# A change to a kernel

A Trainium2 kernel in raw Bass. Each change is traced through the code before it is run; then its result is given, and at the end why.

## The inputs

From the reference program:

~~~python
D_MODEL = 1024
BATCH = 1
SEQ = 1024
DEPTH = 1
MIX_WIDTH = D_MODEL
SB_HEADS = 8
SB_HEAD_DIM = 64
SB_WIDTH = SB_HEADS * SB_HEAD_DIM
SB_SCALE = SB_HEAD_DIM ** -0.5
MLA_HEADS = 4
QK_NOPE = 128
QK_ROPE = 64
V_DIM = 128
Q_LORA = 256
KV_LORA = 128
MLA_WIDTH = MLA_HEADS * V_DIM
MLA_SCALE = (QK_NOPE + QK_ROPE) ** -0.5
ROPE_BASE = 10000.0
IN_COLS = 3 * SB_WIDTH + Q_LORA + KV_LORA + QK_ROPE
D_FF = 4 * D_MODEL
BLOCK_Q = 128
NORM_EPS = 1e-6
_first_inputs = first_inputs
_narrow_inputs = first_inputs
MEM_LEN = 256
BRANCH_WIDTH = 512
N_BRANCHES = 5
GDN_HEADS = 4
GDN_HEAD_DIM = 128
GDN_CONV = 4
GDN_CHUNK = 64
CONF_WIDTH = 31
SWA_Q_HEADS = 8
SWA_KV_HEADS = 2
SWA_HEAD_DIM = 64
WINDOW = 128
REL_BUCKETS = 32
REL_MAX_DIST = 128
LRU_BLOCKS = 8
LRU_BLOCK_W = BRANCH_WIDTH // LRU_BLOCKS
LRU_CONV = 4
LRU_C = 8.0
XATTN_HEADS = 4
XATTN_HEAD_DIM = BRANCH_WIDTH // XATTN_HEADS
IN_COLS_2 = sum(SPLIT_SIZES)
_first_inputs_2 = second_inputs
def setup_inputs(seed=0):
    out = dict(first_inputs(seed))
    for name, value in second_inputs(seed + 1).items():
        if name != "x":
            out[name + "_2"] = value
    return out
def setup_inputs(seed=0):
    import zlib
    import numpy as np
    out = dict(_drawn_inputs(seed))
    spreads = {}
    factors = {'g_pre_2': 3.256,
     'g_post_2': 6.338,
     'b_in_2': 7.649,
     'a_log_2': 3.627,
     'a_dt_bias_2': 2.75,
     'a_norm_g_2': 26.596,
     'b_dw_b_2': 2.77,
     'b_ln_g_2': 29.917,
     'b_ln_b_2': 32.864,
     'c_sinks_2': 200.0,
     'rel_bias_2': 200.0,
     'd_conv_b_2': 62.376,
     'd_w_a_2': 64.0,
     'd_b_a_2': 64.0,
     'd_w_x_2': 64.0,
     'd_b_x_2': 42.896,
     'd_lambda_2': 56.408,
     'g_mem_2': 4.809,
     'd_conv_w_2': 8.0}
    for name, (base, spread) in spreads.items():
        noise = np.random.default_rng([zlib.crc32(name.encode()), seed]).standard_normal(out[name].shape)
        drawn = base * np.exp(spread * noise) if base else spread * noise
        out[name] = __import__('jax').numpy.asarray(drawn.astype(out[name].dtype))
    for name, factor in factors.items():
        out[name] = (out[name] * factor).astype(out[name].dtype)
    return out
~~~

## The kernel

This version passes the check below. Parts that the changes do not touch are left out, as marked.

~~~python
from collections import namedtuple
from contextlib import ExitStack, contextmanager
from math import pi
import numpy as np
import concourse.bass as bass
from concourse import mybir
F32 = mybir.dt.float32
I32 = mybir.dt.int32
F32R = mybir.dt.float32r
ALU = mybir.AluOpType
ACT = mybir.ActivationFunctionType
AX = mybir.AxisListType
P = 128
S = 1024
NB = S // P
D = 1024
DC = D // P
HALF = 512
# ... lines 19 to 21 left out
MLA_H, NOPE, ROPE = 4, 128, 64
# ... lines 23 to 45 left out
def constants():
# ... lines 47 to 60 left out
    half = ROPE // 2
    c[:, C_FREQ] = (10000.0 ** (-(np.arange(P) % half) / half)).astype(np.float32)
    c[:, C_SGN] = np.where(np.arange(P) % ROPE < half, -1, 1)
# ... lines 64 to 94 left out
class Mem:
    def __init__(self, nc):
        self.nc = nc
        self.base = nc.sbuf_base + (-nc.sbuf_base) % 32
        self.ps = nc.alloc_psum_tensor("psum", [P, 8, HALF], F32)[:, :, :]
# ... lines 100 to 109 left out
    def at(self, name, column, dtype, *shape):
        t = self.nc.alloc_sbuf_tensor_at(f"{name}_{self.nc.next_id()}", [P] + list(shape), dtype,
# ... lines 112 to 240 left out
def halves(v):
    return [v[:, h * HALF:(h + 1) * HALF] for h in range(2)]
# ... lines 243 to 262 left out
class Rounds:
    def __init__(self, start, pace):
        self.rounds = [(i, g, kb, P * max(0, kb - 4 * g)) for i in range(SB_H // 2) for g in range(2)
                       for kb in range(4 * g + 3, -1, -1)]
# ... lines 267 to 269 left out
        for _, _, _, c0 in self.rounds:
            self.at.append(self.at[-1] + pace * (0.3 + 0.7 * (HALF - c0) / HALF))
# ... lines 272 to 278 left out
    def ended(self, u):
        return sum(self.ends(v) for v in range(u))
    def sums(self, u):
        return sum(self.steps(v) for v in range(u + 1))
    def steps(self, u):
        _, g, kb, c0 = self.rounds[u]
        return 0 if kb == 0 else 1 if self.begins(u) or kb < 4 * g else 2
# ... lines 286 to 291 left out
def front_phase(nc, m, d):
# ... lines 293 to 302 left out
    m.clear(top=A_RES, end=A_SPLIT)
    x = m.res
    low, res = m.take(5, S), m.take(3, S)
    qr = m.at("q_rope", A_RES, F32, 4, S)
    vm = m.at("v_latent", A_RES + 4 * S, F32, NB, BW)
    xn = m.split
    m.clear(top=A_SPLIT, end=A_WORK)
    normed_at = m.top
    normed = m.take_split("low", 3, S)
    tab, qn, kr, pr, pt = m.take(2, S), m.take(4, S), m.take(S), m.take(S), m.take(S)
    mo_last = m.take(S)
    kn_parts = m.at("k_low", normed_at, F32, 2, S), m.at("k_high", normed_at + 3 * S, F32, 2, S)
    kv_parts = m.at("o_a", normed_at + 2 * S, F32, S), m.at("o_b", normed_at + 5 * S, F32, S)
    def kn(h):
        return kn_parts[h // 2][:, h % 2]
    m.clear(top=A_Y, end=A_T)
    sq, total, plain = m.take(2, HALF), m.take(2, HALF), m.take(2, HALF)
    m.clear(top=A_T)
    pos, ang, turns, red, table = m.take(QUARTER), m.take(QUARTER), m.take(QUARTER), m.take(2, QUARTER), m.take(3, QUARTER)
    pos_i = turns
    m.clear(top=A_Y, end=A_T)
    q, k, v = m.take(2, S), m.take(2, S), m.take(2, NB, P)
    soft, run, aw = m.take(3, 2, HALF), m.take(2, 2, HALF), m.take(2, 2, HALF)
    so_three = m.take(3, S)
    ao = Split(m.at("attended_hi", A_Y, F32R, DC, S), m.at("attended_lo", A_Y + DC * S, F32R, DC, S))
# ... lines 328 to 333 stand in the diff
    nm, rs, ri = (small[:, j] for j in range(3))
    so = [so_three[:, j] for j in range(3)] + [so_last]
    mo = [kv_parts[0], kv_parts[1], mo_last, tab[:, 0]]
    lsq = [res[:, 0], res[:, 1]]
    lroot = res[:, 2]
    z_ps = [m.ps[:, 2 * s:2 * s + 2, :] for s in range(2)]
    o_ps = m.ps[:, 4]
    gp = [m.ps[:, 5], m.ps[:, 6]]
    s_ps = m.ps[:, 5:7, :].rearrange("p a f -> p (a f)")
    l_ps = m.ps[:, 7]
    pace = Pace((0, 25.0), (2, 37.0), (4, 52.0), (len(units), 235.0))
    plan = Rounds(104.0, 9.0)
    U, per_pair = plan.n, plan.per_pair
    T_LOW = pace(len(units)) + 2.0
# ... lines 348 to 359 stand in the diff
               "squared", "gathered", "added", "summed", "logged", "rooted", "scaled", "hi_done", "lo_even", "lo_odd",
               "weights_a", "weights_b", "w_hi", "w_lo", "unit_done", "unit_kept", "stored_a", "stored_b", "stored_c", "v_turned",
               "v_kept", "v_out", "kr_in",
               "staged_a", "staged_b", "z_done", "low_done", "exp_done", "ln_done", "sp_ready",
               "sum_ready", "arg_ready", "a_ready", "av_done", "o_kept",
               "tab_in", "lat_squared", "lat_added", "lat_summed", "lat_logged", "lat_rooted", "lat_scaled",
               "lat_hi", "lat_lo", "k_turned", "k_rope", "product_done", "kept", "q_turned", "q_rope",
               "s_first", "s_done", "max_done", "negated", "p_ready", "inverted", "diagonal", "t_done", "t_low", "t_high", "l_done", "l_copied",
               "l_kept", "out_squared", "out_added", "out_summed", "out_logged", "out_rooted", "out_scaled", "out_hi", "out_lo") as (
            block, params_in, levels_in, x_a, x_b, x_c, x_d, pos_in, reduced, sines, signed, tables_out,
            squared, gathered, added, summed, logged, rooted, scaled, hi_done, lo_even, lo_odd,
            weights_a, weights_b, w_hi, w_lo, unit_done, unit_kept, stored_a, stored_b, stored_c, v_turned,
            v_kept, v_out, kr_in,
            staged_a, staged_b, z_done, low_done, exp_done, ln_done, sp_ready,
            sum_ready, arg_ready, a_ready, av_done, o_kept,
            tab_in, lat_squared, lat_added, lat_summed, lat_logged, lat_rooted, lat_scaled,
            lat_hi, lat_lo, k_turned, k_rope, product_done, kept, q_turned, q_rope,
            s_first, s_done, max_done, negated, p_ready, inverted, diagonal, t_done, t_low, t_high, l_done, l_copied,
            l_kept, out_squared, out_added, out_summed, out_logged, out_rooted, out_scaled, out_hi, out_lo):
        staged, landed, stored, x_in = (staged_a, staged_b), (weights_a, weights_b), (stored_a, stored_b, stored_c), (x_a, x_b, x_c, x_d)
        def slot_free(n):
            if n - 2 < N_IN1:
                return unit_done, max(unit_at(n - 2, 0), unit_at(n - 2, 1)) + 1
            return product_done, {0: 8, 1: 16, 2: 32}[n - 2 - N_IN1]
# ... lines 384 to 390 left out
        def stores_before(r):
            return sum(t % 3 == r % 3 and FRONT[j][0] in "qk" for t, j in enumerate(held[:r]))
        @block.sync
        def _(sp):
            def inputs():
# ... lines 396 to 400 left out
                for h in range(2):
                    yield -8.0 + 3.0 * h
                    cut = slice(h * HALF, (h + 1) * HALF)
# ... lines 404 to 443 left out
            def values_out():
                for i in range(SB_H // 2):
                    yield pair_ready(i) + 1.0
                    sp.wait_ge(v_kept, 2 * i + 2)
                    sp.dma_start(d["v_sb"][i], vt.rearrange("p (b f) -> p b f", b=NB)).then_inc(v_out, 16)
            def latent():
# ... lines 450 to 452 left out
                for part in range(2):
                    for half in range(2):
                        sp.dma_start(low[64 * half:64 * half + 64, 3 + part], res[64 * part:64 * part + 64, turn(j) % 3]).then_inc(kr_in, 16)
# ... lines 456 to 461 left out
        def _(pe):
# ... lines 463 to 518 left out
            def scores_of(u):
                i, g, kb, c0 = plan.rounds[u]
# ... lines 521 to 525 left out
                for e in range(2):
                    rows = slice(64 * e, 64 * e + 64)
                    mm = pe.matmul(z_ps[u % 2][:, e, c0:HALF], k[rows, s, kb * P:(kb + 1) * P],
                                   q[rows, s, g * HALF + c0:(g + 1) * HALF], start=True, stop=True, skip_group_check=True)
                if kb >= 4 * g:
# ... lines 531 to 534 left out
            def sums_of(u):
                i, g, kb, c0 = plan.rounds[u]
                pe.wait_ge(sp_ready, u + 1)
                for e in range(2):
                    mm = pe.matmul(z_ps[u % 2][:, e, c0:HALF], m.c(C_NGEQ), soft[:, u % 3, e, c0:HALF], start=False, stop=True,
                                   skip_group_check=True)
                if not plan.begins(u):
                    c1 = plan.rounds[u - 1][3]
                    pe.wait_ge(sum_ready, plan.sums(u - 1))
                    for e in range(2):
                        mm = pe.matmul(z_ps[u % 2][:, e, c1:HALF], m.c(C_NONE), run[:, (u - 1) % 2, e, c1:HALF],
                                       start=False, stop=True, skip_group_check=True)
                mm.then_inc(arg_ready, 1)
            def values_of(u):
                i, g, kb, c0 = plan.rounds[u]
# ... lines 550 to 552 left out
                for e in range(2):
                    mm = pe.matmul(o_ps[64 * e:64 * e + 64, c0:HALF], v[:, i % 2, kb, 64 * e:64 * e + 64],
                                   aw[:, u % 2, e, c0:HALF], start=plan.begins(u), stop=plan.ends(u), skip_group_check=True)
                mm.then_inc(av_done, 1)
            def latent():
# ... lines 558 to 569 left out
                for n in range(N):
# ... lines 571 to 575 left out
                    if n == 0:
                        pe.wait_ge(lat_lo, 2)
                        pe.wait_ge(lat_logged, 2)
                        pe.wait_ge(v_kept, SB_H)
                    if n == 16:
                        pe.wait_ge(lat_lo, 3)
                    if n >= 3:
                        pe.wait_ge(kept, n - 2)
                    out = m.ps[:, 5 + n % 3]
                    if kind in ("qn", "qr"):
                        for c in range(2):
                            at = slice((2 * j + c) * P, (2 * j + c + 1) * P)
                            hi, lo, source = ws.hi[:, s, at], ws.lo[:, s, at], normed[:, c]
                            pe.matmul(out, hi, halves(source.hi)[h], start=c == 0, stop=False)
                            pe.matmul(out, hi, halves(source.lo)[h], start=False, stop=False)
                            mm = pe.matmul(out, lo, halves(source.hi)[h], start=False, stop=c == 1)
                    elif kind == "kn":
                        at, source = slice(j * P, (j + 1) * P), normed[:, 2]
                        pe.matmul(out, ws.hi[:, s, at], halves(source.hi)[h], start=True, stop=False)
                        pe.matmul(out, ws.hi[:, s, at], halves(source.lo)[h], start=False, stop=False)
                        mm = pe.matmul(out, ws.lo[:, s, at], halves(source.hi)[h], start=False, stop=True)
                    else:
                        mm = three_passes(pe, out, normed[:, 2, j * P:(j + 1) * P], ws[:, s, HALF:S], True, True)
                    mm.then_inc(product_done, 1)
# ... lines 600 to 606 stand in the diff
                            pe.wait_ge(k_rope, 1)
                        else:
                            pe.wait_ge(t_low, t)
                            if wide(t - 1):
                                pe.wait_ge(t_high, wide(t - 1))
                        n = (b + 1) * P
                        rows = slice(64 * (h % 2), 64 * (h % 2) + 64)
                        for c in range(0, n, HALF):
                            w = min(HALF, n - c)
                            pe.matmul(s_ps[:, c:c + w], qn[:, h, b * P:(b + 1) * P], kn(h)[:, c:c + w], start=True, stop=False)
                            mm = pe.matmul(s_ps[:, c:c + w], qr[rows, h // 2, b * P:(b + 1) * P], kr[rows, c:c + w],
                                           start=False, stop=True)
                            if c + w < n:
                                mm.then_inc(s_first, 1)
                        mm = pe.matmul(s_ps[:, b * P:(b + 1) * P], m.c(C_ID), m.c(C_NCAUSAL), start=False, stop=True,
                                       skip_group_check=True)
                        mm.then_inc(s_done, 1)
                    if t >= 1:
                        yield step_at[t] + 0.1
                        w = t - 1
                        pe.wait_ge(t_low, t)
                        if wide(w):
                            pe.wait_ge(t_high, wide(w))
# ... lines 630 to 638 stand in the diff
                        pe.wait_ge(p_ready, t + 1)
                        for kb in range(b + 1):
                            mm = pe.transpose(s_ps[:, kb * P:(kb + 1) * P], pr[:, kb * P:(kb + 1) * P], m.c(C_ID))
                        mm.then_inc(t_done, 1)
            def outputs():
                for n in range(4):
                    yield t_out[n] + 3.5
                    pe.wait_ge(out_added, 3 * n + 3)
                    if n == 0:
                        pe.wait_ge(a_ready, U)
                    pe.matmul(m.ps[:, n], m.c(C_ONE), osum, start=True, stop=True).then_inc(out_summed, 1)
            woven(norm(), stick(), latent(), outputs(), values(), gemm())
        @block.scalar
        def _(act):
            act.preload_act_table_set(LN_EXP)
            def tables():
                yield 26.0
                act.wait_ge(reduced, 17)
                for j in range(2):
                    act.activation(table[:, j], red[:, j], ACT.Sin).then_inc(sines, 1)
                act.preload_act_table_set(LN_EXP)
            def norm():
                for h in range(2):
                    for j in range(DC):
# ... lines 663 to 728 left out
            def stick():
                for u in range(U + 1):
                    if u >= 1:
# ... lines 732 to 737 left out
                        act.activation(aw[:, w % 2, :, c0:HALF], z_ps[w % 2][:, :, c0:HALF], ACT.Exp).then_inc(a_ready, 1)
                    if u < U:
                        c0 = plan.rounds[u][3]
                        yield plan.time(u, 0.3)
                        part = soft[:, u % 3, :, c0:HALF]
# ... lines 743 to 746 left out
            def latent():
                yield T_LOW + 1.0
                act.wait_ge(unit_kept, len(units))
                for r in range(3):
                    act.wait_ge(stored[r], 16 * sum(t % 3 == r and FRONT[j][0] in "qk" for t, j in enumerate(held)))
# ... lines 752 to 769 left out
                act.wait_ge(lat_summed, 2)
                act.activation(lroot, s_ps, ACT.Ln, bias=m.c(C_EPS, 1), scale=1.0 / KV_LORA).then_inc(lat_logged, 1)
                act.wait_ge(lat_logged, 2)
                act.activation(lroot, lroot, ACT.Exp, scale=-0.5).then_inc(lat_rooted, 1)
                yield T_LOW + 19.0
                act.wait_ge(lat_scaled, 3)
                act.activation(normed.hi[:, 2], low[:, 2], ACT.Copy).then_inc(lat_hi, 1)
                for n in range(N):
                    yield gemm_at + n * gemm_pace + 1.8
                    kind, j, h = latent_unit(n)
                    act.wait_ge(product_done, n + 1)
                    if n == 8:
                        act.wait_ge(lat_lo, 3)
                        act.wait_ge(k_rope, 1)
                    if n == 16:
                        act.wait_ge(product_done, 16)
                    if kind == "qn":
                        to = halves(qn[:, j])[h]
                    elif kind == "qr":
                        to = halves(qr[:, j])[h]
                    elif kind == "kn":
                        to = halves(kn(j))[h]
                    else:
                        to = vm[:, j]
                    act.activation(to, m.ps[:, 5 + n % 3], ACT.Copy).then_inc(kept, 1)
# ... lines 795 to 801 stand in the diff
                                   scale=MLA_SCALE, accum_out=rs[:, t:t + 1]).then_inc(p_ready, 1)
                    yield step_at[t] + 0.8 * (step_at[t + 1] - step_at[t])
                    act.wait_ge(t_done, t + 1)
                    if t >= 1:
                        act.wait_ge(l_done, t)
                    w = min(n, HALF)
                    act.activation(pt[:, 0:w], s_ps[:, 0:w], ACT.Copy).then_inc(t_low, 1)
            def outputs():
                for n, (kind, half) in enumerate(OUT):
                    source = so if kind == "sb" else mo
                    for j in range(4):
                        yield t_out[n] + 0.7 * j
# ... lines 814 to 820 stand in the diff
                            act.wait_ge(out_added, 3 * n + j - 2 if j >= 3 else 3 * n + 1 if j == 2 else 3 * n)
                        act.activation(osq[j % 2], halves(source[j])[half], ACT.Square).then_inc(out_squared, 1)
                    yield t_out[n] + 4.6
                    act.wait_ge(out_summed, n + 1)
                    act.activation(osum, m.ps[:, n], ACT.Ln, bias=m.c(C_EPS, 1), scale=1.0 / BW).then_inc(out_logged, 1)
                    act.wait_ge(out_logged, n + 1)
                    act.activation(osum, osum, ACT.Exp, scale=-0.5).then_inc(out_rooted, 1)
                    for j in range(4):
                        yield t_out[n] + 7.0 + 0.8 * j
                        act.wait_ge(out_scaled, 4 * n + j + 1)
                        if n == 0 and j == 0:
                            act.wait_ge(av_done, U)
                        act.activation(halves(ao.hi[:, 4 * (kind == "mla") + j])[half], halves(source[j])[half], ACT.Copy).then_inc(out_hi, 1)
            woven(norm(), norm_roots(), tables(), stick(), latent(), outputs(), values(), gemm(), weights())
        @block.gpsimd
        def _(pool):
            def norm():
                for h in range(2):
                    for j in range(1, DC, 2):
                        yield t_norm1[h] + 6.7 + 1.2 * j
                        pool.wait_ge(hi_done, h * DC + j + 1)
                        pool.tensor_tensor(halves(xn.lo[:, j])[h], plain[:, j % 2], halves(xn.hi[:, j])[h].bitcast(F32),
                                           ALU.subtract).then_inc(lo_odd, 1)
            def weights():
                for n in range(len(slots)):
# ... lines 846 to 850 left out
            def stick():
                for u in range(U):
# ... lines 853 to 855 left out
                    i, g, kb, c0 = plan.rounds[u]
# ... lines 857 to 860 left out
                    if plan.begins(u):
                        pool.tensor_copy(new[:, :, c0:HALF], part[:, :, c0:HALF]).then_inc(sum_ready, 1)
# ... lines 863 to 865 left out
                    pool.tensor_tensor(new[:, :, c1:HALF], old[:, :, c1:HALF], part[:, :, c1:HALF], ALU.add).then_inc(sum_ready, 1)
# ... lines 867 to 870 left out
        def _(dve):
# ... lines 872 to 925 left out
            def stick():
                for u in range(U):
                    i, g, kb, c0 = plan.rounds[u]
                    part, z = soft[:, u % 3, :, c0:HALF], z_ps[u % 2][:, :, c0:HALF]
# ... lines 930 to 943 left out
            def keep(u):
                i, g, kb, c0 = plan.rounds[u]
                dve.wait_ge(av_done, u + 1)
                dve.tensor_copy(so[i][:, g * HALF:(g + 1) * HALF], o_ps).then_inc(o_kept, 1)
            def latent():
# ... lines 949 to 956 left out
                dve.wait_ge(k_turned, 2)
                dve.tensor_tensor(kr, kr, low[:, 4], ALU.add).then_inc(k_rope, 1)
                yield T_LOW + 11.0
                dve.wait_ge(lat_rooted, 1)
                for c in range(2):
                    dve.scalar_tensor_tensor(low[:, c], low[:, c], m.p("q_a_g", c), lroot, ALU.mult, ALU.mult).then_inc(lat_scaled, 1)
                yield T_LOW + 15.0
                for c in range(2):
                    dve.wait_ge(lat_hi, c + 1)
                    dve.tensor_tensor(normed.lo[:, c], low[:, c], normed.hi[:, c].bitcast(F32), ALU.subtract).then_inc(lat_lo, 1)
                yield T_LOW + 17.5
                dve.wait_ge(lat_rooted, 2)
                dve.scalar_tensor_tensor(low[:, 2], low[:, 2], m.p("kv_a_g"), lroot, ALU.mult, ALU.mult).then_inc(lat_scaled, 1)
                yield T_LOW + 20.5
                dve.wait_ge(lat_hi, 3)
                dve.tensor_tensor(normed.lo[:, 2], low[:, 2], normed.hi[:, 2].bitcast(F32), ALU.subtract).then_inc(lat_lo, 1)
                yield gemm_at + 16 * gemm_pace + 2.0
                dve.wait_ge(kept, 16)
                for j in range(2):
                    dve.tensor_tensor(qr[:, j], qr[:, j], tab[:, 0], ALU.mult).then_inc(q_turned, 1)
                    dve.tensor_tensor(qr[:, 2 + j], qr[:, 2 + j], tab[:, 1], ALU.mult).then_inc(q_turned, 1)
                yield gemm_at + 22 * gemm_pace
                for j in range(2):
                    dve.wait_ge(q_turned, 2 * j + 2)
# ... lines 981 to 987 stand in the diff
                            dve.tensor_reduce(peak[:, t, 0:1], s_ps[:, 0:HALF], AX.X, ALU.max).then_inc(max_done, 1)
                            yield step_at[t] + 0.22 * (step_at[t + 1] - step_at[t])
                            dve.wait_ge(s_done, t + 1)
                            dve.tensor_reduce(peak[:, t, 1:2], s_ps[:, HALF:n], AX.X, ALU.max).then_inc(max_done, 1)
                            dve.wait_ge(max_done, t + 1 + wide(t))
                            dve.tensor_scalar(nm[:, t:t + 1], peak[:, t, 0:1], peak[:, t, 1:2], -MLA_SCALE, ALU.max, ALU.mult).then_inc(negated, 1)
                        else:
# ... lines 995 to 1006 stand in the diff
                        dve.wait_ge(l_copied, t)
                        dve.tensor_tensor(to, to, l_ps[:, P:2 * P], ALU.mult).then_inc(l_kept, 1)
                    if t < T:
                        yield step_at[t] + 0.5 * (step_at[t + 1] - step_at[t])
                        dve.wait_ge(p_ready, t + 1)
                        dve.reciprocal(ri[:, t:t + 1], rs[:, t:t + 1]).then_inc(inverted, 1)
                        dve.wait_ge(inverted, t + 1)
                        dve.tensor_scalar(dg[:, t % 2], m.c(C_ID), ri[:, t:t + 1], None, ALU.mult).then_inc(diagonal, 1)
                        if n > HALF:
                            yield step_at[t] + 0.8 * (step_at[t + 1] - step_at[t])
                            dve.wait_ge(t_done, t + 1)
                            dve.wait_ge(l_done, t)
                            dve.tensor_copy(pt[:, HALF:n], s_ps[:, HALF:n]).then_inc(t_high, 1)
            def outputs():
                for n, (kind, half) in enumerate(OUT):
                    source, gain = (so, m.p("sb_g", 0, 4)) if kind == "sb" else (mo, m.p("mla_g", 0, 4))
                    for j in range(1, 4):
                        yield t_out[n] + 0.7 * j + 0.8
                        dve.wait_ge(out_squared, 4 * n + j + 1)
                        if j >= 2:
                            dve.wait_ge(out_added, 3 * n + j - 1)
                        elif n >= 1:
                            dve.wait_ge(out_scaled, 4 * n)
                        dve.tensor_tensor(osum, osq[0] if j == 1 else osum, osq[j % 2], ALU.add).then_inc(out_added, 1)
                    for j in range(4):
                        yield t_out[n] + 6.2 + 0.8 * j
                        dve.wait_ge(out_rooted, n + 1)
                        part = halves(source[j])[half]
                        dve.scalar_tensor_tensor(part, part, gain[:, j:j + 1], osum, ALU.mult, ALU.mult).then_inc(out_scaled, 1)
                    for j in range(4):
                        yield t_out[n] + 9.5 + 0.8 * j
                        to = 4 * (kind == "mla") + j
# ... lines 1039 to 1041 left out
                        dve.tensor_tensor(halves(ao.lo[:, to])[half], halves(source[j])[half], halves(ao.hi[:, to])[half].bitcast(F32),
# ... lines 1043 to 1047 left out
def wide(column):
    return column.unsqueeze(2).to_broadcast([P, 4, P])
# ... lines 1050 to 1057 left out
SWA_ORDER = [2 * (2 * g + t) + half for g in range(2) for half in range(2) for t in range(2)]
# ... lines 1059 to 1069 left out
Unit = namedtuple("Unit", "kind tile half slot begins kc at")
class Stream:
    def __init__(self, order):
        self.slots, self.units = [], []
        for j in order:
            if j == "ab":
                for h in range(2):
                    self.units.append(Unit("ab", 0, h, None, h == 0, DC, 0))
# ... lines 1078 to 1089 left out
    def add(self, kind, tile):
        self.slots.append((kind, tile))
        slot, kc = len(self.slots) - 1, BT if kind == "br" else DC
        for t in range(DC // kc):
            for h in range(2):
                self.units.append(Unit(kind, tile + t, h, slot, t == 0 and h == 0, kc, t * kc))
    def kept_by_dve(self, n):
        return sum(u.kind == "br" for u in self.units[:n])
# ... lines 1098 to 1106 left out
    def index(self, kind, tile, half=1):
        return next(n for n, u in enumerate(self.units) if (u.kind, u.tile, u.half) == (kind, tile, half))
IN2_ORDER = (list(range(12, 16)) + list(range(12)) + ["ab", 16, 17, 28, 29, 18, 19, 24, 25, 26, 27, 20, 21, 30, 31, 32, 33, 22, 23]
             + list(range(34, 54)))
# ... lines 1111 to 1131 left out
def mixer_phase(nc, m, d):
# ... lines 1133 to 1148 left out
    ab, ab_raw, ab_w = m.take(NB, 8), m.take(DC, 8), m.take_split("ab", DC, 8)
    sx, se, sw, sw2, sacc, sea = (m.take(NB * 4 + 4) for _ in range(6))
# ... lines 1151 to 1178 left out
    pb, ib, sb = [m.ps[:, n] for n in (2, 3)], [m.ps[:, n] for n in (4, 5)], [m.ps[:, n] for n in (6, 7)]
# ... lines 1180 to 1184 left out
    U = 3 * NB
# ... lines 1186 to 1188 left out
    at_p = [T_DELTA + c * T_PERIOD for c in range(NB)]
# ... lines 1190 to 1194 left out
    at_long.append(at_long[-1] + 110.0)
# ... lines 1196 to 1202 left out
    with phase(nc, "weights_a", "weights_b", "w_hi", "w_lo", "unit_done", "kept_act", "kept_dve", "zeroed", "short_chain",
# ... lines 1204 to 1217 left out
               "wq_in", "wq_mem", "wk_a", "wk_b", "kv_mem_in", "v_turned", "wv_kept", "s_done", "s_kept", "max_done", "max_sink", "negated",
# ... lines 1219 to 1236 left out
            wq_in, wq_mem, wk_a, wk_b, kv_mem_in, v_turned, wv_kept, s_done, s_kept, max_done, max_sink, negated,
# ... lines 1238 to 1249 left out
        def _(sp):
# ... lines 1251 to 1282 left out
            def delta_in():
                for c in range(NB):
# ... lines 1285 to 1297 left out
            def delta_out():
                for c in range(NB):
# ... lines 1300 to 1302 left out
            def band():
# ... lines 1304 to 1309 left out
                sp.wait_ge(o_out, 16 * NB)
# ... lines 1311 to 1316 left out
            def windows():
                for w in range(U):
# ... lines 1319 to 1322 left out
                    if w == 0:
                        sp.wait_ge(o_out, 16 * NB)
# ... lines 1325 to 1341 left out
                    for half in range(2):
                        sp.dma_start(wk[64 * half:64 * half + 64, n % 2, :, 0:width],
# ... lines 1344 to 1377 left out
            def branches():
                for n, b in enumerate(BRANCHES):
                    for k in range(BT):
                        q = n * BT + k
                        yield y_due(q) - (90.0 if n else 12.0)
                        if q == 0:
# ... lines 1384 to 1386 left out
                            sp.wait_ge(o_out, 16 * NB)
# ... lines 1388 to 1401 left out
        def _(pe):
            def gemm():
                for n, unit in enumerate(st.units):
                    s = None if unit.slot is None else unit.slot % 2
                    out = gp[st.bank(n)] if unit.kind != "ab" else gp[st.bank(n)][0:8]
                    for k in range(unit.kc):
# ... lines 1408 to 1421 left out
                        if unit.kind == "out" and unit.tile == 0 and unit.half == 0:
# ... lines 1423 to 1429 left out
                        xh, xl = halves(source.hi[:, k])[unit.half], halves(source.lo[:, k])[unit.half]
# ... lines 1431 to 1434 left out
            def decay_rates():
# ... lines 1436 to 1438 left out
                for c in range(NB):
                    mm = pe.transpose(ib[0][:, c * 8:(c + 1) * 8], flat[0:8, c * P:(c + 1) * P], m.c(C_ID)[0:8, 0:8])
                mm.then_inc(ab_turned, 1)
            def memory():
                for k in range(DC):
                    yield T_MEM + 2.0 * k
                    pe.wait_ge(mem_squared, k + 1)
                    pe.matmul(sb[0][:, 0:MEM], m.c(C_ONE), mem_sq[:, k % 2], start=(k == 0), stop=(k == DC - 1)).then_inc(mem_summed, 1)
# ... lines 1447 to 1455 left out
                for j in range(MEM // P):
# ... lines 1457 to 1460 left out
                    for k in range(DC):
                        mm = pe.matmul(sb[j], mem[:, k, j * P:(j + 1) * P], mem_w[:, k], start=(k == 0), stop=(k == DC - 1))
# ... lines 1463 to 1478 left out
            def prepare():
                for c in range(NB):
# ... lines 1481 to 1516 left out
            def inverse():
                for c in range(NB):
# ... lines 1519 to 1549 left out
            def scan():
                for c in range(NB):
# ... lines 1552 to 1559 left out
                    for h in range(4):
                        mm = pe.matmul(sb[0][:, h * P:(h + 1) * P], hd(rows[:, s, 0])[:, h], hd(inv_t[:, s])[:, h], start=True, stop=True)
# ... lines 1562 to 1567 left out
                    for h in range(4):
                        pe.matmul(sb[1][:, h * P:(h + 1) * P], hd(inv_t[:, s])[:, h], hd(rows[:, s, 2])[:, h], start=True, stop=False)
                        mm = pe.matmul(sb[1][:, h * P:(h + 1) * P], hd(nw)[:, h], hd(state[:, s])[:, h], start=False, stop=True)
# ... lines 1571 to 1573 left out
                    for h in range(4):
                        mm = pe.matmul(sb[0][:, h * P:(h + 1) * P], hd(rows[:, s, 1])[:, h], hd(vn)[:, h], start=True, stop=True)
# ... lines 1576 to 1579 left out
                    for h in range(4):
                        pe.matmul(sb[1][:, h * P:(h + 1) * P], hd(state[:, s])[:, h], hd(qd[:, s])[:, h], start=True, stop=False)
                        mm = pe.matmul(sb[1][:, h * P:(h + 1) * P], hd(vn)[:, h], hd(attn[:, s])[:, h], start=False, stop=True)
# ... lines 1583 to 1586 left out
                    pe.matmul(sb[0], m.c(C_ONE), osq, start=True, stop=True).then_inc(o_summed, 1)
            def windows():
                for w in range(U + 1):
                    if w >= 1:
# ... lines 1591 to 1597 left out
                        else:
                            pe.wait_ge(up_kept, 7 * NB)
                        for i in range(4):
                            for kb in range(width // P):
                                mm = pe.transpose(ib[i // 2][:, i % 2 * MEM + kb * P:i % 2 * MEM + (kb + 1) * P],
                                                  sc[:, v % 2, i, kb * P:(kb + 1) * P], m.c(C_ID))
                        mm.then_inc(t_turned, 1)
                    if w < U:
                        n, g, width = window_of(w)
                        yield at_w[w]
                        if w == 0:
                            pe.wait_ge(v1, NB)
                            pe.wait_ge(k2, NB)
# ... lines 1611 to 1618 left out
                        else:
                            pe.wait_ge(wq_in, 16 * (n + 1))
                            pe.wait_ge(wk_in[n % 2], 48 * (n // 2 + 1))
                            for t in range(2):
                                for half in range(2):
                                    part = slice(64 * half, 64 * half + 64)
                                    mm = pe.matmul(pb[half][:, t * MEM:t * MEM + width], wq[part, 0, 2 * g + t],
                                                   wk[part, n % 2, g, 0:width], start=True, stop=True)
                        mm.then_inc(s_done, 1)
                        if g == 0:
                            if w >= 2:
                                pe.wait_ge(wo_kept, w - 1)
                            else:
                                pe.wait_ge(o_scaled, NB)
                                pe.wait_ge(o_logged, NB)
                            for kb in range(width // P):
                                mm = pe.transpose(sb[w % 2][:, 2 * P + kb * P:3 * P + kb * P], wv[:, n % 2, kb * P:(kb + 1) * P], m.c(C_ID))
                            mm.then_inc(v_turned, 1)
                    if w >= 1:
# ... lines 1638 to 1644 left out
                        if g is None:
                            for h in range(4):
                                for kb in range(2):
                                    mm = pe.matmul(sb[v % 2][:, h * P:(h + 1) * P], mem_v[:, kb, h * P:(h + 1) * P],
                                                   pt[:, v % 2, h // 2, h % 2 * MEM + kb * P:h % 2 * MEM + (kb + 1) * P],
                                                   start=kb == 0, stop=kb == 1)
                        else:
                            pe.wait_ge(wv_kept, n + 1)
                            for t in range(2):
                                for kb in range(width // P):
                                    for half in range(2):
                                        mm = pe.matmul(sb[v % 2][64 * half:64 * half + 64, t * P:(t + 1) * P],
                                                       wvt[:, n % 2, kb, 64 * g:64 * g + 64],
                                                       pt[:, v % 2, half, t * MEM + kb * P:t * MEM + (kb + 1) * P],
                                                       start=kb == 0, stop=kb == width // P - 1)
# ... lines 1660 to 1679 left out
        def _(act):
            run = Tables(act)
            def gemm():
# ... lines 1683 to 1693 left out
                for n, unit in enumerate(st.units):
                    yield pace(n + 1) + 0.2
                    h = unit.half
# ... lines 1697 to 1701 left out
                    elif unit.kind == "in2":
                        j = unit.tile
                        shift = bias_in[:, j:j + 1]
                        if j < N_CONV:
# ... lines 1706 to 1710 left out
                            run(x[:, q % 2, pad + h * HALF:pad + (h + 1) * HALF], ps, ACT.Identity, bias=shift).then_inc(kept_act, 1)
# ... lines 1712 to 1752 left out
            def decay_rates():
                yield t_ab + 7.0
                act.wait_ge(ab_turned, 1)
                run(ab, ib[0][:, 0:NB * 8].rearrange("p (c f) -> p c f", f=8), ACT.Copy).then_inc(ab_rows, 1)
# ... lines 1757 to 1760 left out
                run(se[:, 0:NB * 4], sx[:, 0:NB * 4], ACT.Abs).then_inc(ab_abs, 1)
                act.wait_ge(ab_abs, 2)
                run(se[:, 0:NB * 4], se[:, 0:NB * 4], ACT.Exp, scale=-1.0).then_inc(ab_exp, 1)
            def rates():
                n = NB * 4
# ... lines 1766 to 1771 left out
            def memory():
# ... lines 1773 to 1781 left out
                run(mem_root, sb[0][:, 0:MEM], ACT.Ln, bias=m.c(C_EPS, 1), scale=1.0 / D).then_inc(mem_logged, 1)
# ... lines 1783 to 1788 left out
                for j in range(MEM // P):
                    yield T_MEM + 100.0 + 14.0 * j
                    act.wait_ge(mem_v_done, j + 1)
                    run(mem_v0[:, j], sb[j], ACT.Copy).then_inc(mem_kept, 1)
# ... lines 1793 to 1817 left out
            def prepare():
                for c in range(NB):
# ... lines 1820 to 1843 left out
            def inverse():
                for c in range(NB):
# ... lines 1846 to 1851 left out
            def scan():
                for c in range(NB):
# ... lines 1854 to 1857 left out
                    run(nw, sb[0], ACT.Copy, scale=-1.0).then_inc(w_kept, 1)
# ... lines 1859 to 1862 left out
                    run(vn, sb[1], ACT.Copy).then_inc(v_kept, 1)
# ... lines 1864 to 1867 left out
                    run(osq, sb[1], ACT.Square).then_inc(o_squared, 1)
                    yield at_s[c] + 12.5
                    act.wait_ge(o_summed, c + 1)
                    run(osq, sb[0], ACT.Ln, bias=m.c(C_EPS, 1), scale=1.0 / P).then_inc(o_logged, 1)
                    act.wait_ge(o_logged, c + 1)
                    run(osq, osq, ACT.Exp, scale=-0.5).then_inc(o_rooted, 1)
            def windows():
                for w in range(U + 1):
# ... lines 1876 to 1884 left out
                    if w < U:
                        n, g, width = window_of(w)
                        s = w % 2
                        if g == 0:
# ... lines 1889 to 1892 left out
                            run(wvt[:, n % 2, 0:width // P], sb[w % 2][:, 2 * P:2 * P + width].rearrange("p (c f) -> p c f", f=P),
# ... lines 1894 to 1950 left out
        def _(dve):
# ... lines 1952 to 1996 left out
            def decay_rates():
                n = NB * 4
# ... lines 1999 to 2011 left out
                dve.tensor_tensor(ab, ab, m.p("ab_bias", 0, 8).unsqueeze(1).to_broadcast([P, NB, 8]), ALU.add).then_inc(biased, 1)
                dve.wait_ge(biased, 2)
                dve.tensor_tensor(sx[:, 0:n].rearrange("p (c h) -> p c h", h=4), ab[:, :, 4:8],
                                  m.p("a_dt", 0, 4).unsqueeze(1).to_broadcast([P, NB, 4]), ALU.add).then_inc(biased, 1)
# ... lines 2016 to 2019 left out
                dve.scalar_tensor_tensor(m.decay, sacc[:, 0:n].rearrange("p (c h) -> p c h", h=4), -1.0,
                                         sea[:, 0:4].unsqueeze(1).to_broadcast([P, NB, 4]), ALU.mult, ALU.mult).then_inc(ab_chain, 1)
# ... lines 2022 to 2044 left out
            def prepare():
# ... lines 2046 to 2050 left out
                for c in range(NB):
# ... lines 2052 to 2058 left out
                    dve.tensor_tensor(hd(gw), over_heads(m.c(C_ONE)), wide(m.decay[:, c]), ALU.mult).then_inc(spread, 1)
                    dve.tensor_tensor(hd(bw), over_heads(m.c(C_ONE)), wide(m.beta[:, c]), ALU.mult).then_inc(spread, 1)
# ... lines 2061 to 2074 left out
                    dve.tensor_tensor(hd(lt), hd(pb[0]), wide(gc), ALU.subtract).then_inc(diff_done, 1)
# ... lines 2076 to 2107 left out
                    dve.tensor_tensor(hd(rows[:, s, 0]), hd(pb[0]), wide(bg), ALU.mult).then_inc(k1, 1)
                    dve.wait_ge(kx_done, c + 1)
                    dve.tensor_tensor(hd(rows[:, s, 1]), hd(pb[0]), wide(kx), ALU.mult).then_inc(k2, 1)
                    dve.tensor_tensor(hd(rows[:, s, 2]), hd(pb[1]), wide(m.beta[:, c]), ALU.mult).then_inc(v1, 1)
            def inverse():
                for c in range(NB):
# ... lines 2114 to 2142 left out
            def scan():
                for c in range(NB):
# ... lines 2145 to 2151 left out
                    for h in range(4):
                        dve.scalar_tensor_tensor(hd(state[:, 1 - s])[:, h], hd(state[:, s])[:, h], last[:, s, h:h + 1],
                                                 hd(sb[0])[:, h], ALU.mult, ALU.add).then_inc(state_ready, 1)
# ... lines 2155 to 2158 left out
                    dve.scalar_tensor_tensor(yo, sb[1], m.p("a_norm", 0, 1), osq, ALU.mult, ALU.mult).then_inc(o_scaled, 1)
# ... lines 2160 to 2168 left out
            def windows():
                for w in range(U + 2):
                    s = w % 2
                    if w >= 2:
# ... lines 2173 to 2180 left out
                        dve.tensor_copy(wy[:, r, 0:cols], sb[r][:, 0:cols]).then_inc(wo_kept, 1)
# ... lines 2182 to 2203 left out
                    if w < U:
# ... lines 2205 to 2219 left out
                        dve.tensor_reduce(mx[:, s], sc[:, s, :, 0:width], AX.X, ALU.max).then_inc(max_done, 1)
                        dve.wait_ge(max_done, w + 1)
# ... lines 2222 to 2248 left out
            def products():
                for n, unit in enumerate(st.units):
# ... lines 2251 to 2253 left out
                    b, t, h = unit.tile // DC, unit.tile % DC, unit.half
# ... lines 2255 to 2274 left out
FeedUnit = namedtuple("FeedUnit", "kind tile half slot")
class Feed:
# ... lines 2277 to 2293 left out
    def passes(self, kind, base):
        for h in range(2):
            for j in range(DC):
                self.slots.append((kind, base + j))
                self.units.append(FeedUnit(kind, base + j, h, len(self.slots) - 1))
    def both(self, kind, tile):
        self.slots.append((kind, tile))
        self.units += [FeedUnit(kind, tile, h, len(self.slots) - 1) for h in range(2)]
    def index(self, kind, tile, half):
        return next(n for n, u in enumerate(self.units) if (u.kind, u.tile, u.half) == (kind, tile, half))
    def ups(self, n):
        return sum(u.kind == "up" for u in self.units[:n])
    def adds(self, n):
        return n - self.ups(n)
def feed_phase(nc, m, d, ao):
# ... lines 2309 to 2317 left out
    tmp, sq, total = m.take(2, HALF), m.take(2, HALF), m.take(2, HALF)
# ... lines 2319 to 2330 left out
    def added_by(kind, tile, half):
        return st.adds(st.index(kind, tile, half) + 1)
    def hidden_by(tile, half):
        return st.ups(st.index("up", tile, half) + 1)
# ... lines 2335 to 2337 left out
    with phase(nc, "weights_a", "weights_b", "w_hi", "w_lo", "unit_done", "relu_done", "squared", "h_hi", "h_lo", "added",
# ... lines 2339 to 2351 left out
        def _(sp):
# ... lines 2353 to 2364 left out
            def residual():
                for h in range(2):
                    cut = slice(h * HALF, (h + 1) * HALF)
# ... lines 2368 to 2373 left out
            def spill():
                for h in range(2):
                    cut = slice(h * HALF, (h + 1) * HALF)
# ... lines 2377 to 2625 left out
SCRATCH = {
    "rope": (2, P, S), "in1": (8, P, S), "v_sb": (SB_H // 2, P, NB * P),
# ... lines 2628 to 2637 left out
def layout(inp):
# ... lines 2639 to 2645 left out
    def cols(v):
        return v.reshape(-1, P).T
# ... lines 2648 to 2652 left out
    qb = w_qb.reshape(Q_LORA, MLA_H, NOPE + ROPE)
    qr = qb[:, :, NOPE:].reshape(Q_LORA, MLA_H * ROPE)
    kvb = w_kvb.reshape(KV_LORA, MLA_H, 2 * P)
# ... lines 2656 to 2658 left out
    out = {
        "x": np.ascontiguousarray(g["x"][0].T),
# ... lines 2661 to 2686 left out
    def taps(w):
        k, c = w.shape
        return w.T.reshape(c // P, P, k).transpose(1, 0, 2).reshape(P, -1)
    def spread(v):
        return np.broadcast_to(v.reshape(1, -1), (P, v.size))
    out.update({
        "mem": np.ascontiguousarray(g["mem_2"][0].T),
# ... lines 2694 to 2702 left out
        "rel_bias": np.ascontiguousarray(g["rel_bias_2"].T[SWA_ORDER]),
# ... lines 2704 to 2721 left out
def kernel(**inputs):
# ... lines 2723 to 2732 left out
    return np.ascontiguousarray(r.results[0]["out_x"].T)[None]
~~~

## The check

Each version is built for the chip and then run in the instruction-level simulator with its race detector on. The run must end, and the outputs must be finite and agree with the reference within bounds. A version can fail by a data race, a semaphore race, a deadlock, NaN or inf, wrong values, a read of memory that it has not written, or a refusal by the build. The simulator fills memory that was never written with NaN and refuses most reads of bytes that still belong to an earlier tile.

## Change 1, to the kernel above

~~~diff
--- before.py
+++ after.py
@@ -328,6 +328,9 @@
     m.clear(top=A_T)
     so_last, vt = m.take(S), m.take(S)
     T = MLA_H * NB
+    rows_order = list(range(NB - 1, -1, -1))
+    def row_of(t):
+        return rows_order[t // MLA_H]
     small = m.take(3, T)
     osum, dg, peak = m.take(HALF), m.take(2, P), m.take(T, 2)
     osq = [halves(vt)[h] for h in range(2)]
@@ -348,12 +351,12 @@
     gemm_at, gemm_pace = T_LOW + 24.0, 2.0
     step_at = [gemm_at + N * gemm_pace + 3.0]
     for t in range(T + 2):
-        step_at.append(step_at[-1] + 5.6 + 4.4 * (min(t, T - 1) // MLA_H + 1) / NB)
+        step_at.append(step_at[-1] + 5.6 + 4.4 * (row_of(min(t, T - 1)) + 1) / NB)
     t_norm1 = (18.0, 27.0)
     t_out = [plan.at[U] + 20.0, plan.at[U] + 29.0, max(plan.at[U] + 38.0, step_at[T // 2 + 1]), step_at[T] + 3.0]
-    OUT = [("sb", 0), ("sb", 1), ("mla", 0), ("mla", 1)]
+    OUT = [("sb", 0), ("sb", 1), ("mla", 1), ("mla", 0)]
     def wide(t):
-        return max(0, t + 1 - MLA_H * (HALF // P))
+        return sum(row_of(v) >= HALF // P for v in range(t + 1))
     def pair_ready(i):
         return pace(unit_at(FRONT.index(("v", i)), 1) + 1) + 8.0
     with phase(nc, "params_in", "levels_in", "x_a", "x_b", "x_c", "x_d", "pos_in", "reduced", "sines", "signed", "tables_out",
@@ -600,7 +603,7 @@
                 for t in range(T + 1):
                     if t < T:
                         yield step_at[t]
-                        b, h = t // MLA_H, t % MLA_H
+                        b, h = row_of(t), t % MLA_H
                         if t == 0:
                             pe.wait_ge(kept, N)
                             pe.wait_ge(q_rope, 2)
@@ -630,9 +633,9 @@
                         pe.wait_ge(l_kept, w)
                         pe.wait_ge(diagonal, w + 1)
                         pe.matmul(l_ps[:, P:2 * P], m.c(C_ONE), dg[:, w % 2], start=True, stop=True)
-                        for kb in range(w // MLA_H + 1):
+                        for kb in range(row_of(w) + 1):
                             mm = pe.matmul(l_ps[:, 0:P], vm[:, kb, w % MLA_H * P:(w % MLA_H + 1) * P], pt[:, kb * P:(kb + 1) * P],
-                                           start=(kb == 0), stop=(kb == w // MLA_H))
+                                           start=(kb == 0), stop=(kb == row_of(w)))
                         mm.then_inc(l_done, 1)
                     if t < T:
                         yield step_at[t] + 0.6 * (step_at[t + 1] - step_at[t])
@@ -795,7 +798,7 @@
                 for t in range(T):
                     yield step_at[t] + 0.3 * (step_at[t + 1] - step_at[t])
                     act.wait_ge(negated, t + 1)
-                    n = (t // MLA_H + 1) * P
+                    n = (row_of(t) + 1) * P
                     if t >= 1:
                         act.wait_ge(t_done, t)
                     act.activation(pr[:, 0:n], s_ps[:, 0:n], ACT.Exp, bias=nm[:, t:t + 1],
@@ -814,7 +817,7 @@
                         if kind == "sb":
                             act.wait_ge(o_kept, 2 * j + half + 1)
                         else:
-                            act.wait_ge(l_kept, T // 2 * (half + 1))
+                            act.wait_ge(l_kept, T // 2 * (n - 1))
                         if n == 0 and j == 0:
                             act.wait_ge(v_out, 16 * (SB_H // 2))
                         if n >= 1 or j >= 2:
@@ -981,7 +984,7 @@
                     dve.tensor_tensor(qr[:, j], qr[:, j], qr[:, 2 + j], ALU.add).then_inc(q_rope, 1)
                 for t in range(T + 1):
                     if t < T:
-                        n = (t // MLA_H + 1) * P
+                        n = (row_of(t) + 1) * P
                         if n > HALF:
                             yield step_at[t] + 0.12 * (step_at[t + 1] - step_at[t])
                             dve.wait_ge(s_first, wide(t))
@@ -995,12 +998,12 @@
                             yield step_at[t] + 0.22 * (step_at[t + 1] - step_at[t])
                             dve.wait_ge(s_done, t + 1)
                             dve.tensor_reduce(peak[:, t, 0:1], s_ps[:, 0:n], AX.X, ALU.max).then_inc(max_done, 1)
-                            dve.wait_ge(max_done, t + 1)
+                            dve.wait_ge(max_done, t + 1 + wide(t))
                             dve.tensor_scalar(nm[:, t:t + 1], peak[:, t, 0:1], -MLA_SCALE, None, ALU.mult).then_inc(negated, 1)
                     if t >= 1:
                         yield step_at[t] + 0.4 * (step_at[t + 1] - step_at[t])
                         w = t - 1
-                        b = w // MLA_H
+                        b = row_of(w)
                         dve.wait_ge(l_done, t)
                         to = mo[w % MLA_H][:, b * P:(b + 1) * P]
                         dve.tensor_copy(to, l_ps[:, 0:P]).then_inc(l_copied, 1)
~~~

### Trace

1. The hunks in order.
- Hunk 1: new `rows_order` = 7..0 and `row_of(t)` = 7 - t//4, with MLA_H = 4 and T = 32.
- Hunk 2: step lengths follow `row_of`; `OUT` becomes sb0, sb1, mla1, mla0; `wide(t)` counts steps up to t with row >= 4.
- Hunks 3 and 4 (PE): score row `b`, and the value loop's bound and stop flag (s_ps in banks 5-6, l_ps in bank 7).
- Hunks 5 and 6 (ACT): `n`, and the output wait `l_kept, T // 2 * (n - 1)`.
- Hunks 7 and 8 (DVE): `n`, the narrow branch's `max_done` wait, and the column block `b` of `mo`.

2. Index ranges. `row_of(0..3)` = 7, `row_of(15)` = 4, `row_of(16)` = 3, `row_of(31)` = 0. The `step_at` loop runs to T+1 but clamps with `min(t, T - 1)`. At t = T the DVE uses w = 31, so b = 0. No index leaves the list. `wide` gives 1 at t = 0, 16 at t = 15, and stays 16.

3. Does s_first count match? PE increments inside `if c + w < n`. For b = 7, n = 1024: only c = 0 increments. For b = 4, n = 640: once as well. For b = 3, n = 512: c + w = 512, no increment. That gives 16 increments over t = 0..15, and DVE waits `s_first, wide(t)` = t+1 there. Equal.

4. max_done. A wide step adds two, so after t = 0 the count is 2 and the wait is 0+1+1 = 2. After t = 15: 32, wait 16+16. At t = 16 one reduce gives 33, and the edited wait `t + 1 + wide(t)` = 33. At t = 31: 48 against 48. The old wait t+1 would have been met too early here, before that step's reduce; the edit closes it.

5. t_high. DVE increments at each `n > HALF`, so t = 0..15. PE scores at t wait `t_high, wide(t - 1)`: t = 1 wants 1, t = 16 wants 16, t = 31 wants 16. PE values for w wait `t_high, wide(w)`. All are reachable, and bank 6 is not rewritten before the DVE copy out of it.

6. The first step is now a wide one. Does anything in banks 5-7 or pt still have an earlier user? PE at t = 0 waits `kept, N`, after ACT emptied the last product in `m.ps[:, 5 + n % 3]`, plus `q_rope, 2` and `k_rope, 1`. All columns of kn and all blocks of vm are covered by `kept, N`, so row 7 reads nothing unwritten. DVE's first pt write waits `t_done, 1` and `l_done, 0`; a zero wait already occurs as `pe.wait_ge(l_kept, w)` at w = 0. pt lies 14S into the old xn region, and the chain through t_done, kept and `unit_kept, len(units)` orders it after the xn readers.

7. PSUM conflicts in a wide step. DVE reduces bank 5 after s_first while PE still works in bank 6; the causal matmul at `b * P` for b = 4..7 lies in columns 512..1023, which is bank 6. For b <= 3 it is in bank 5, and DVE waits s_done. Each bank's first score matmul has start=True, which by the Trainium skill's PSUM page clears the bits over that bank, so nothing is left from the transposes. The transposes wait p_ready, behind negated and both reductions.

8. The value products. For w = 0, kb runs 0..7 with stop at 7, reading pt[:, 0:1024]: the low half from ACT, the high half from DVE. For w = 31, only kb = 0, start and stop together. pt is rewritten only after `l_done, t`. dg[:, t % 2] is rewritten after DVE's own `l_done, t`, which covers the reader at t-2.

9. Queue order and deadlock. Per step the planned places are scores 0, values +0.1, reductions 0.12 and 0.22, exp 0.3, keep 0.4, diagonal 0.5, transposes 0.6, copies 0.8. The shortest step is 5.6 + 0.55 = 6.15, so 0.12 of it is 0.74, still after 0.1. Every producer precedes its consumer in time. Step 0 itself starts 3.0 after the products end, as before.

10. The output order. mla half 1 needs rows 4..7, which are t = 0..15: wait 16*(2-1) = 16. Half 0 needs all 32: 16*(3-1) = 32. l_kept 16 is issued in DVE iteration 16, at step_at[16] plus 0.4 of a step; `t_out[2]` is at least step_at[17]. The sum of 32 steps is unchanged, so step_at[32] stands; from step_at[17] to it are 15 steps, 84 + 19.8 = 103.8. The last keep lies at step_at[32] + 2.46, before t_out[3] at +3.0.

11. Output n = 2 scales mo columns 512..1023 in place while DVE later fills columns 0..511 from rows 3..0. Disjoint bytes. DVE's scaling waits `out_rooted`, which descends from ACT's squares behind l_kept.

12. Aliasing of ao with so. From A_Y: q, k, v take 6S, soft 3S, run 2S, aw 2S, so `so_three` starts at 13S, which is ao.lo[:, 5]. Formerly n = 2 overwrote half 0, last read at n = 0; now it overwrites half 1, read at n = 1. Can the write overtake those reads? At the tightest, t_out[2] = t_out[1] + 9. The n = 1 subtracts for j = 0..2 are placed at t_out[1] + 9.5, 10.3 and 11.1; the third n = 2 add is at t_out[1] + 11.9, behind them on DVE. That add's increment makes out_added 9; PE waits it, then ACT's Ln and Exp give out_rooted 3, which DVE waits before n = 2 scaling and subtracts. ACT's n = 1 copies end at +9.4, before its n = 2 Ln at +13.6. The Trainium skill gives both engines strict FIFO queues, so out_rooted 3 stands behind every read of so half 1.

13. The mo aliases (normed part 2, mo_last, tab 0): their last reads are the latent products, for mo_last the xn readers, and DVE's q turning, all before step 0 through kept and q_rope. Writing block 7 first changes nothing. Lines 1039 to 1041, with further waits before the ao.lo write, are left out; the printed chain in step 12 suffices.

14. Weighing. No operand changed engine or memory, no allocation grew, and every count matches at t = 0, 15, 16 and 31. The riskiest new access is the ao.lo write over so half 1 at n = 2, closed by `dve.wait_ge(out_rooted, n + 1)`. The values are the same rows in another order. The forecast is a pass.

Verdict before the run: it passes the check (chance of passing: 90 in 100).

### Result

The version passed the check. It also gave the right result on a Trainium2 chip.

## Why change 1 passed

A near version failed with a data race:

~~~text
RaceCondition: Single-core race (core 0)
READ(buffer_145_146) without proper synchronization with prior op WRITE(buffer_145_146) which is DVE instruction #296, but this READ is only synchronized with DVE instructions through #295.
Prior Instruction I-4583 : DVE TensorReduce wait:S[s_done_147]>=17 out=[dt.float32@buffer_145_146_set+32:[[64, 128], [1, 1]]] in=[dt.float32@psum_set+2560:[[4096, 128], [1, 512]]] op=AluOpType.max axis=AxisListType.X  update:S[max_done_147]++1
[cut]
~~~

From that version to this one:

~~~diff
--- before.py
+++ after.py
@@ -999,5 +999,5 @@
                             dve.wait_ge(s_done, t + 1)
                             dve.tensor_reduce(peak[:, t, 0:1], s_ps[:, 0:n], AX.X, ALU.max).then_inc(max_done, 1)
-                            dve.wait_ge(max_done, t + 1)
+                            dve.wait_ge(max_done, t + 1 + wide(t))
                             dve.tensor_scalar(nm[:, t:t + 1], peak[:, t, 0:1], -MLA_SCALE, None, ALU.mult).then_inc(negated, 1)
                     if t >= 1:
~~~

The easiest place to break is the count on `max_done`. With `rows_order` descending, the wide steps t = 0 to 15 come first and add two each, so the count is 32 before t = 16. There `n` is 512, so the narrow branch runs and its single reduce brings the count to 33. The line `dve.wait_ge(max_done, t + 1 + wide(t))` asks for 17 + 16 = 33, which only that reduce can supply.

The near version differs from this one only there: it waits for `t + 1`, 17, already met. Its message fits t = 16. The prior TensorReduce I-4583 waits `s_done_147` >= 17, reads 512 columns and writes at offset +32, which is `peak[:, 16, 0:1]`. The cut message does not name the reader; it is likely the `tensor_scalar` that makes `nm`, synchronized only through DVE instruction #295 while the reduce is #296.

In the ascending order the narrow steps came first, one increment each, so `t + 1` was exact there. The message shows that on VectorE a read after a write still needs a wait or an explicit drain, and the Trainium skill's VectorE page says that the pipeline drain after each op does not make it safe.

The trace in hindsight. The forecast was right. Step 4 decided it: it recounted `max_done` at t = 0, 15, 16 and 31 (2, 32, 33, 48) and saw that the old wait "would have been met too early here". The near version's race at `s_done` 17 confirms that. Step 12 rests partly on planned times, and lines before the `ao.lo` subtract are left out; its own times recount correctly (11.1 against 11.9, and 9.4 against 13.6). The result settles the doubts about `so` and `mo` aliasing and the 16 and 32 on `l_kept` for this schedule. Step 14 ranked the `ao.lo` write as riskiest; the near version shows that the `max_done` wait is a proven break.

To carry over. When a loop over steps with unequal increment counts is reordered, recount every cumulative wait at the first step after the kind changes, including waits between two instructions of the same VectorE queue.
